# A change to a kernel

A Trainium2 kernel in Tile. Each change is traced through the code before it is run; then its result is given, and at the end why.

## The inputs

From the reference program:

~~~python
D_MODEL = 1024
BATCH = 1
SEQ = 512
DEPTH = 1
CHUNK = 64
BAND_PREV = 8
BAND = (BAND_PREV + 1) * CHUNK
REL_CLIP = 256
N_REL = REL_CLIP + CHUNK
W_A = D_MODEL // 2
HEAD_A = 64
H_A = W_A // HEAD_A
W_B = D_MODEL // 2
HEAD_B = 64
H_B = W_B // HEAD_B
DECAY_LORA = 64
A_LORA = 64
GATE_LORA = 128
D_FF = 4 * D_MODEL
ATT_COLS = 3 * W_A
RWKV_COLS = 3 * W_B + DECAY_LORA + A_LORA + GATE_LORA
GATE_COLS = 2 * D_MODEL
IN_COLS = ATT_COLS + RWKV_COLS + GATE_COLS
RMS_EPS = 1e-6
GN_EPS = HEAD_B * 1e-5
NEG_INF = -1e30
DEPTH_2 = 2
N_EVEN = (DEPTH_2 + 1) // 2
N_ODD = DEPTH_2 // 2
MIX_WIDTH = D_MODEL
HALF = MIX_WIDTH // 2
ML_HEADS = 4
ML_HD = HALF // ML_HEADS
ML_CHUNK = 64
FOX_HEADS = 8
FOX_HD = HALF // FOX_HEADS
FOX_QBLOCK = 128
SSM_HEADDIM = 64
SSM_HEADS = HALF // SSM_HEADDIM
SSM_GROUPS = 2
SSM_HPG = SSM_HEADS // SSM_GROUPS
SSM_STATE = 128
SSM_CONV = 4
SSM_CHUNK = 128
SSM_CONV_CH = HALF + 2 * SSM_GROUPS * SSM_STATE
POOL_WINDOWS = (2, 4, 8, 16)
FFN_CONV = 3
def setup_inputs(seed=0):
    out = dict(first_inputs(seed))
    for name, value in second_inputs(seed + 1).items():
        if name != "x":
            out[name + "_2"] = value
    return out
def setup_inputs(seed=0):
    import zlib
    import numpy as np
    out = dict(_drawn_inputs(seed))
    spreads = {}
    factors = {'ev_ml_norm_2': 8.0,
     'od_conv_b_2': 8.0,
     'od_d_skip_2': 8.0,
     'od_ssm_norm_2': 8.0,
     'od_pool_b_2': 8.0,
     'od_pool_scale_2': 2.824,
     'ffn_conv_b_2': 6.562}
    for name, (base, spread) in spreads.items():
        noise = np.random.default_rng([zlib.crc32(name.encode()), seed]).standard_normal(out[name].shape)
        drawn = base * np.exp(spread * noise) if base else spread * noise
        out[name] = __import__('jax').numpy.asarray(drawn.astype(out[name].dtype))
    for name, factor in factors.items():
        out[name] = (out[name] * factor).astype(out[name].dtype)
    return out
~~~

## The kernel

This version passes the check below. Parts that the changes do not touch are left out, as marked.

~~~python
import math
from contextlib import ExitStack
import numpy as np
import concourse.bass as bass
import concourse.tile as tile
from concourse import mybir
F32 = mybir.dt.float32
F32R = mybir.dt.float32r
BF16 = mybir.dt.bfloat16
AF = mybir.ActivationFunctionType
ALU = mybir.AluOpType
PSUM = bass.MemoryType.PSUM
D = 1024
S = 512
NT = 4
KD = 8
FF1 = 4096
FF2 = 2816
ALPHA = math.sqrt(2.0)
E05 = math.exp(-0.5)
NEG = -1e30
U2 = 18
_COLS = [
# ... lines 24 to 29 left out
COL, NPAR = {}, 0
# ... lines 31 to 33 left out
_ROWS = [
# ... lines 35 to 39 left out
ROW, NROW = {}, 0
# ... lines 41 to 43 left out
_CST = [
# ... lines 45 to 47 left out
CST, NCST = {}, 0
# ... lines 49 to 51 left out
def _constants():
    c = np.zeros((128, NCST), np.float32)
    def put(n, a):
        c[: a.shape[0], CST[n] : CST[n] + a.shape[1]] = a
# ... lines 56 to 59 left out
    half = np.concatenate([(s < t) * 1.0, (s <= t) * 1.0], 1)
    put("gmask", np.tile(np.concatenate([half, half], 0), (1, 2)))
# ... lines 62 to 69 left out
    rc = np.zeros((128, 64))
    for g, w in enumerate((2, 4, 8, 16)):
        rc[:, g * 16 : g * 16 + 16] = 1.0 / np.minimum(np.arange(16) + 1, w)
    put("rcnt", rc)
# ... lines 74 to 77 left out
class Builder:
    def __init__(self, tc, A, dbg=None):
        self.tc, self.nc, self.A = tc, tc.nc, A
        self.dbg = dbg or {}
        self.n = 0
        self.first = {}
    def nm(self, s):
        self.n += 1
        return f"{s}_{self.n}"
    def pool(self, es, name, bufs=1, psum=False, side=None):
        kw = {"space": PSUM} if psum else {}
        if side:
            kw["side"] = side
        return es.enter_context(self.tc.tile_pool(name=name, bufs=bufs, reuse_waits="tile", **kw))
    def wchunk(self, src, a, b, lo_eng=None):
        nc = self.nc
        raw = self.wp.tile([128, 1024], F32, tag="raw", bufs=2, name=self.nm("raw"))
        nc.sync.dma_start(raw.rearrange("p (a b) -> p a b", a=a), src)
        hi = self.wp.tile([128, 1024], F32R, tag="whi", bufs=2, name=self.nm("whi"))
        lo = self.wp.tile([128, 1024], F32R, tag="wlo", bufs=2, name=self.nm("wlo"))
        nc.scalar.activation(hi, raw, AF.Copy)
        (lo_eng or nc.vector).tensor_tensor(lo, raw, hi.bitcast(F32), op=ALU.subtract)
        return hi.rearrange("p (a b) -> p a b", a=a), lo.rearrange("p (a b) -> p a b", a=a)
    def dense_A(self, xk, w, col0, pp, tag="mm", nf=2, half=None, ps=None, lo_eng=None):
        nc = self.nc
        K = len(xk)
        kc = 8 // nf
        if ps is None:
            ps = [pp.tile([128, 512], F32, tag=tag, name=self.nm("psA")) for _ in range(nf)]
        cs = slice(0, 512) if half is None else slice(half * 256, half * 256 + 256)
        for k0 in range(0, K, kc):
            hi, lo = self.wchunk(w[k0 * 128 : (k0 + kc) * 128, col0 : col0 + nf * 128].rearrange("(k p) c -> p k c", p=128), kc, nf * 128, lo_eng)
            for f in range(nf):
                fs = slice(f * 128, f * 128 + 128)
                for a, wt in ((0, hi), (1, hi), (0, lo)):
                    for k in range(kc):
                        first = k0 == 0 and k == 0 and a == 0 and wt is hi
                        i = nc.tensor.matmul(
                            ps[f][:, cs], wt[:, k, fs], xk[k0 + k][a][:, cs],
                            start=first and half != 1,
                            stop=(k0 + kc >= K and k == kc - 1 and wt is lo), skip_group_check=half is not None,
                        )
                        if first and half == 0:
                            self.first[id(ps[f])] = i
                        elif first and half == 1:
                            self.order(self.first.pop(id(ps[f])), i)
        return ps
    def dense_A_start(self, xk, specs):
        ps = [self.dense_A(xk, *sp, half=0, lo_eng=self.nc.gpsimd) for sp in specs]
        for p, sp in zip(ps, specs):
            self.dense_A(xk, *sp, half=1, ps=p, lo_eng=self.nc.gpsimd)
        return ps
    def dense_B(self, xk, w, col0, pp, tag="mm", width=512, toks=(0, 1, 2, 3), lo_eng=None):
        nc = self.nc
        K = len(xk)
        kc = 1024 // width
        if width == 512:
            ps = {t: pp.tile([128, 512], F32, tag=tag, name=self.nm("psB")) for t in toks}
        else:
            two = [pp.tile([128, 512], F32, tag=tag, name=self.nm("psB")) for _ in range(2)]
            ps = {t: two[t // 2][:, (t % 2) * 256 : (t % 2) * 256 + 256] for t in toks}
        for k0 in range(0, K, kc):
            hi, lo = self.wchunk(
                w[k0 * 128 : (k0 + kc) * 128, col0 : col0 + width].rearrange("(k p) c -> p k c", p=128), kc, width, lo_eng)
            for a, wt in ((0, hi), (1, hi), (0, lo)):
                for k in range(kc):
                    for t in toks:
                        first = k0 == 0 and k == 0 and a == 0 and wt is hi
                        if width == 256:
                            first = first and t % 2 == 0
                        nc.tensor.matmul(
                            ps[t], xk[k0 + k][a][:, t * 128 : t * 128 + 128], wt[:, k, :],
                            start=first, stop=(k0 + kc >= K and k == kc - 1 and wt is lo), skip_group_check=(width == 256),
                        )
        return ps
    def close_B(self, xk, w, pp, add, post):
        ps = self.dense_B(xk, w, 0, pp)
        for t in range(4):
            add(t, 0, ps[t])
        for toks in ((0, 1), (2, 3)):
            ps = self.dense_B(xk, w, 512, pp, toks=toks, lo_eng=self.nc.gpsimd)
            for t in toks:
                add(t, 1, ps[t])
                post(t)
    def split(self, src, hi, lo, lo_eng=None):
        nc = self.nc
        nc.scalar.activation(hi, src, AF.Copy)
        (lo_eng or nc.vector).tensor_tensor(lo, src, hi.bitcast(F32), op=ALU.subtract)
    def xpair(self, pool, n, tag, bufs=1):
        hi = pool.tile([128, n, 512], F32R, tag=tag + "h", bufs=bufs, name=self.nm(tag + "h"))
        lo = pool.tile([128, n, 512], F32R, tag=tag + "l", bufs=bufs, name=self.nm(tag + "l"))
        return hi, lo
    @staticmethod
    def klist(pair, n=None):
        hi, lo = pair
        return [(hi[:, k, :], lo[:, k, :]) for k in range(n or hi.shape[1])]
    def to_T(self, xn, n, pair, t, pp, tag, k0=0):
        nc = self.nc
        hi, lo = pair
        for q in range(0, n, 4):
            m = min(4, n - q)
            ps = pp.tile([128, 512], F32, tag=tag, name=self.nm("psT"))
            for j in range(m):
                nc.tensor.transpose(ps[:, j * 128 : j * 128 + 128], xn[:, (q + j) * 128 : (q + j + 1) * 128], self.ident)
            v = ps.rearrange("p (j c) -> p j c", j=4)[:, 0:m, :]
            self.split(v, hi[:, k0 + q : k0 + q + m, t * 128 : t * 128 + 128], lo[:, k0 + q : k0 + q + m, t * 128 : t * 128 + 128])
    def brow(self, pool, name, n=1024, bufs=1):
        g = pool.tile([128, n], F32, tag="row_" + name, bufs=bufs, name=self.nm(name))
        src = self.A["rows"]
        self.nc.gpsimd.dma_start(g, bass.AP(tensor=src.tensor, offset=src.offset + ROW[name], ap=[[0, 128], [1, n]]))
        return g
    def stat(self, n):
        return self.sp.tile([128, n], F32, tag=f"st{n}", bufs=8, name=self.nm("st"))
    def rsqrt(self, out, src, n, scale, eps):
        nc = self.nc
        nc.vector.tensor_scalar(out, src, scale, eps, op0=ALU.mult, op1=ALU.add)
        nc.gpsimd.tensor_tensor(out, out, self.mhalf[:, 0:n], op=ALU.pow)
    def rms_n(self, xs, g, out, tmp):
        nc = self.nc
        ss = self.stat(2)
        for j in range(2):
            self.sq_half(xs[j], tmp[:, j * 512 : j * 512 + 512], ss, j)
        self.rms_apply(xs, ss, g, out)
    def sq_half(self, x, junk, ss, j):
        self.nc.scalar.activation(junk, x, AF.Square, accum_out=ss[:, j : j + 1])
    def rms_apply(self, xs, ss, g, out):
        nc = self.nc
        r = self.stat(1)
        nc.vector.tensor_tensor(r, ss[:, 0:1], ss[:, 1:2], op=ALU.add)
        self.rsqrt(r, r, 1, 1.0 / D, 1e-6)
        for j in range(2):
            js = slice(j * 512, j * 512 + 512)
            nc.vector.scalar_tensor_tensor(out[:, js], xs[j], r, g[:, js], op0=ALU.mult, op1=ALU.mult)
    def ln_apply(self, x, st, g, b):
        nc = self.nc
        mv = self.stat(2)
        nc.vector.bn_aggr(mv, st)
        r = self.stat(1)
        self.rsqrt(r, mv[:, 1:2], 1, 1.0, 1e-5)
        for j in range(2):
            js = slice(j * 512, j * 512 + 512)
            nc.vector.scalar_tensor_tensor(x[:, js], x[:, js], mv[:, 0:1], g[:, js], op0=ALU.subtract, op1=ALU.mult)
            nc.vector.scalar_tensor_tensor(x[:, js], x[:, js], r, b[:, js], op0=ALU.mult, op1=ALU.add)
    def p(self, name, j=0, n=1):
        c = COL[name] + j
        return self.par[:, c : c + n]
    def c(self, name, n):
        o = CST[name]
        return self.cst[:, o : o + n]
    def build(self, stop=None):
        tc, nc, A = self.tc, self.nc, self.A
        with ExitStack() as es:
# ... lines 230 to 233 left out
            self.cst = self.cp.tile([128, NCST], F32, name="cst")
            self.par = self.cp.tile([128, NPAR], F32, name="par")
# ... lines 236 to 238 left out
            self.mhalf = self.cp.tile([128, 8], F32, name="mhalf")
# ... lines 240 to 262 left out
    def finish(self):
        for t in range(4):
            self.nc.sync.dma_start(self.A["out"][t * 128 : t * 128 + 128, :], self.xN[:, t, :])
        self.xn_es.close()
    def block1_in(self):
        nc, A = self.nc, self.A
        self.xT = self.xpair(self.xp, KD, "xT")
        with ExitStack() as es:
# ... lines 271 to 273 left out
            for t in range(4):
                x = ld.tile([128, 1024], F32, tag="x", bufs=2, name=self.nm("x"))
                nc.sync.dma_start(x, A["x"][t * 128 : t * 128 + 128, :])
                tmp = ld.tile([128, 1024], F32, tag="h", bufs=2, name=self.nm("h"))
                h = ld.tile([128, 1024], F32, tag="h2", bufs=2, name=self.nm("h2"))
                self.rms_n([x[:, 0:512], x[:, 512:1024]], g, h, tmp)
                self.to_T(h, 8, self.xT, t, pp, "t", 0)
    def block1_mix(self, es, stop):
        nc, A = self.nc, self.A
        w_in = A["w_in"]
        xk = self.klist(self.xT)
        yp = self.pool(es, "y1")
        self.ya = [yp.tile([128, 512], F32, name=f"ya{i}") for i in range(4)]
        self.yb = [yp.tile([128, 512], F32, name=f"yb{i}") for i in range(4)]
        ps_es = ExitStack()
        mm = self.mm = self.pool(ps_es, "psmm", 2, psum=True)
        self.ax = self.pool(ps_es, "psax", 2, psum=True)
        self.ch = self.pool(ps_es, "psch", 1, psum=True)
# ... lines 292 to 299 left out
        dr = rw_es.enter_context(self.tc.tile_pool(name="rwd", bufs=1, space=bass.MemoryType.DRAM))
        self.minv = [[dr.tile([4, 4, 2, 64, 64], F32, name=f"{n}{i}") for n in ("mD", "tD", "ttD")] for i in range(2)]
        z = rp.tile([128, 1024], F32, tag="u4", bufs=9, name="zero")
# ... lines 303 to 306 left out
        def derive(name, src, n, s1, s2):
            d[name] = dp.tile([128, n], F32, name="d_" + name)
            nc.vector.tensor_scalar(d[name], self.p(src, 0, n), s1, s2, op0=ALU.mult, op1=ALU.add)
# ... lines 310 to 313 left out
        d["c1"] = dp.tile([128, 2], F32, name="d_c1")
        nc.vector.memset(d["c1"][:, 0:1], 8.0 * math.log(2.0))
        nc.vector.memset(d["c1"][:, 1:2], 64e-5)
        lora = self.lora = dp.tile([128, 2, 512], F32, name="lora")
# ... lines 318 to 320 left out
        lw = self.lw = dp.tile([128, 2, 512], F32, name="lw")
        ps = self.dense_A(xk, w_in, 3072, mm)
        for f in range(2):
            sh = rp.tile([128, 512], F32, tag="u2", bufs=U2, name=self.nm("sh"))
# ... lines 325 to 331 left out
        self.after = None
# ... lines 333 to 341 left out
        hb = gp.tile([128, 16], F32, name="hb")
# ... lines 343 to 345 left out
        def gate_pair(fp):
            for j in range(2):
                ps = self.dense_A(xk, w_in, 3328 + j * 1024 + fp * 256, mm)
                row = []
                for f in range(2):
                    gt = gp.tile([128, 512], F32, tag="gate", bufs=13, name=self.nm("gate"))
                    ft = j * 8 + fp * 2 + f
                    nc.scalar.activation(gt, ps[f], AF.Tanh, scale=0.5, bias=hb[:, ft : ft + 1])
                    nc.vector.tensor_scalar(gt, gt, 0.5, 0.5, op0=ALU.mult, op1=ALU.add)
                    row.append(gt)
                self.gates.append(row)
        self.gate_pair = gate_pair
        for fp in range(3):
# ... lines 359 to 366 left out
    def block1_out(self, es):
        nc, A = self.nc, self.A
        mm = self.mm
        xk = self.klist(self.xT)
        self.xn_es = ExitStack()
        self.xN = self.pool(self.xn_es, "xn", side="right").tile([128, 4, 1024], F32, name="xN")
        for t in range(4):
            nc.gpsimd.dma_start(self.xN[:, t, :], A["x"][t * 128 : t * 128 + 128, :])
        with ExitStack() as es2:
# ... lines 376 to 384 left out
            for fp in range(4):
# ... lines 386 to 392 left out
                for f in range(2):
                    nc.vector.tensor_tensor(gts[0][f], gts[0][f], gts[1][f], op=ALU.add)
                    self.split(gts[0][f], mg[0][:, fp * 2 + f, :], mg[1][:, fp * 2 + f, :])
            self.ps_es.close()
            m_es.close()
            self.g_es.close()
            np_ = self.pool(es2, "norm")
            g1 = self.brow(np_, "post_mix_g")
            g2 = self.brow(np_, "pre_ffn_g")
            pp = self.pool(es2, "psB", 8, psum=True)
            self.xT = self.xpair(self.xp, KD, "xT")
            u = np_.tile([128, 4, 1024], F32, name="u")
            ss = [self.sp.tile([128, 2], F32, name=self.nm("ss")) for _ in range(4)]
            junk = np_.tile([128, 1024], F32, name="junk")
            def add(t, j, ps):
                us = u[:, t, j * 512 : j * 512 + 512]
                nc.scalar.activation(us, ps, AF.Copy)
                self.sq_half(us, junk[:, j * 512 : j * 512 + 512], ss[t], j)
            def post(t):
                h2 = lambda a: [a[:, 0:512], a[:, 512:1024]]
                self.rms_apply(h2(u[:, t, :]), ss[t], g1, u[:, t, :])
                nc.vector.tensor_tensor(self.xN[:, t, :], self.xN[:, t, :], u[:, t, :], op=ALU.add)
                self.rms_n(h2(self.xN[:, t, :]), g2, u[:, t, :], junk)
                self.to_T(u[:, t, :], 8, self.xT, t, pp, "mm", 0)
            self.close_B(self.klist(mg), A["w_out"], pp, add, post)
    def block1_ffn(self):
        nc, A = self.nc, self.A
        xk = self.klist(self.xT)
        with ExitStack() as es:
            hp = self.pool(es, "hid")
            pp = self.pool(es, "psF", 8, psum=True)
            g1 = self.brow(hp, "post_ffn_g")
            u = hp.tile([128, 4, 1024], F32, name="u")
            ss = [self.sp.tile([128, 2], F32, name=self.nm("ss")) for _ in range(4)]
            junk = hp.tile([128, 1024], F32, name="junk")
            early = self.dense_A_start(xk, [(A["w_up"], fp * 256, pp, "mm", 2) for fp in range(2)])
            for half in range(2):
                hid = self.xpair(hp, 16, "hid")
                for fp in range(8):
                    if half == 0 and fp < 2:
                        ps = early[fp]
                    else:
                        ps = self.dense_A(xk, A["w_up"], half * 2048 + fp * 256, pp)
                    for f in range(2):
                        k = fp * 2 + f
                        r = hp.tile([128, 512], F32, tag="r", bufs=3, name=self.nm("r"))
                        nc.scalar.activation(r, ps[f], AF.Relu)
                        nc.scalar.activation(hid[0][:, k, :], r, AF.Square)
                        nc.vector.tensor_tensor(r, r, r, op=ALU.mult)
                        nc.vector.tensor_tensor(hid[1][:, k, :], r, hid[0][:, k, :].bitcast(F32), op=ALU.subtract)
                w = A["w_down"][half * 2048 : half * 2048 + 2048, :]
                if half == 0:
                    for j in range(2):
                        ps = self.dense_B(self.klist(hid), w, j * 512, pp)
                        for t in range(4):
                            nc.scalar.activation(u[:, t, j * 512 : j * 512 + 512], ps[t], AF.Copy)
            self.xT = self.xpair(self.xp, KD, "xT")
            def add(t, j, ps):
                us = u[:, t, j * 512 : j * 512 + 512]
                nc.vector.tensor_tensor(us, ps, us, op=ALU.add)
                self.sq_half(us, junk[:, j * 512 : j * 512 + 512], ss[t], j)
            def post(t):
                self.rms_apply([u[:, t, 0:512], u[:, t, 512:1024]], ss[t], g1, u[:, t, :])
                nc.vector.tensor_tensor(self.xN[:, t, :], self.xN[:, t, :], u[:, t, :], op=ALU.add)
                self.to_T(self.xN[:, t, :], 8, self.xT, t, pp, "mm", 0)
            self.close_B(self.klist(hid), w, pp, add, post)
    def close_ln(self, xk, w, gn, bn, np_, pp, last=False, added=False):
        nc = self.nc
        g, b = self.brow(np_, gn), self.brow(np_, bn)
        if not last:
            self.xT = self.xpair(self.xp, KD, "xT")
        st = [self.sp.tile([128, 2, 6], F32, tag="bnst", bufs=8, name=self.nm("bnst")) for _ in range(4)]
        def add(t, j, ps):
            xs = self.xN[:, t, j * 512 : j * 512 + 512]
            if added:
                nc.vector.tensor_tensor(xs, ps, xs, op=ALU.add)
            else:
                nc.vector.scalar_tensor_tensor(xs, xs, ALPHA, ps, op0=ALU.mult, op1=ALU.add)
            nc.vector.bn_stats(st[t][:, j, :], xs)
        def post(t):
            self.ln_apply(self.xN[:, t, :], st[t], g, b)
            if not last:
                self.to_T(self.xN[:, t, :], 8, self.xT, t, pp, "mm", 0)
            else:
                nc.sync.dma_start(self.A["out"][t * 128 : t * 128 + 128, :], self.xN[:, t, :])
        self.close_B(xk, w, pp, add, post)
    def conv_ffn(self, l):
        nc, A = self.nc, self.A
        xk = self.klist(self.xT)
        up, dn = A[f"fup{l}"], A[f"fdn{l}"]
        with ExitStack() as es:
            hp = self.pool(es, "hid")
            pp = self.pool(es, "psF", 8, psum=True)
            f0 = 0
            early = self.dense_A_start(xk, [(up, j * FF2, pp, "mm", 2) for j in range(2)])
            for half, nf in enumerate((12, 10)):
                hid = self.xpair(hp, 12, "hid")
                for fp in range(nf // 2):
                    vs = []
                    for j in range(2):
                        if f0 + fp == 0:
                            ps = early[j]
                        else:
                            ps = self.dense_A(xk, up, j * FF2 + (f0 + fp * 2) * 128, pp)
                        for f in range(2):
                            ft = j * 22 + f0 + fp * 2 + f
                            v = hp.tile([128, 512], F32, tag="v", bufs=6, name=self.nm("v"))
                            nc.scalar.activation(v, ps[f], AF.Identity, scale=self.p(f"fcw{l}", 88 + ft), bias=self.p(f"fcb{l}", ft))
                            for tap, sh in ((1, 1), (0, 2)):
                                nc.vector.scalar_tensor_tensor(v[:, sh:], ps[f][:, : 512 - sh], self.p(f"fcw{l}", tap * 44 + ft), v[:, sh:], op0=ALU.mult, op1=ALU.add)
                            if j == 1:
                                nc.scalar.activation(v, v, AF.Silu)
                            vs.append(v)
                    for f in range(2):
                        k = fp * 2 + f
                        nc.vector.tensor_tensor(vs[f], vs[f], vs[2 + f], op=ALU.mult)
                        self.split(vs[f], hid[0][:, k, :], hid[1][:, k, :])
                kl = self.klist(hid, nf)
                w = dn[f0 * 128 : (f0 + nf) * 128, :]
                if half == 0:
                    for j in range(2):
                        ps = self.dense_B(kl, w, j * 512, pp)
                        for t in range(4):
                            xs = self.xN[:, t, j * 512 : j * 512 + 512]
                            nc.vector.scalar_tensor_tensor(xs, xs, ALPHA, ps[t], op0=ALU.mult, op1=ALU.add)
                else:
                    self.close_ln(kl, w, f"ln2_g{l}", f"ln2_b{l}", hp, pp, last=(l == 1), added=True)
                f0 += nf
    def log1pexp_neg_abs(self, out, u):
        nc = self.nc
        nc.scalar.activation(out, u, AF.Abs)
        nc.scalar.activation(out, out, AF.Exp, scale=-1.0)
        nc.scalar.activation(out, out, AF.Ln, bias=1.0)
    def layer0(self):
        nc, A = self.nc, self.A
        xk = self.klist(self.xT)
        W = A["ev_w_in"]
        with ExitStack() as es:
            yp = self.pool(es, "y2")
            y = self.xpair(yp, 8, "y2")
            with ExitStack() as es2:
                lp = self.pool(es2, "l0")
                dr = es2.enter_context(self.tc.tile_pool(name="l0d", bufs=1, space=bass.MemoryType.DRAM))
# ... lines 536 to 538 left out
                sel = lp.tile([32, 8, 128], F32, name="sel")
                nc.gpsimd.dma_start(sel, A["sel"])
                one = lp.tile([64, 512], F32, name="one")
                nc.gpsimd.memset(one, 1.0)
                ps = self.dense_A(xk, A["ev_wg"], 0, mm, nf=1)[0]
                gu = lp.tile([128, 512], F32, name="gu")
                nc.scalar.activation(gu, ps, AF.Identity, bias=self.p("b_gate"))
                F = lp.tile([64, 512], F32, name="F")
# ... lines 547 to 549 left out
                nF = lp.tile([64, 512], F32, name="nF")
                nc.vector.tensor_scalar(nF[32:64, :], F[32:64, :], -1.0, None, op0=ALU.mult)
                fd = dr.tile([8, 512], F32, name="fd")
                nc.gpsimd.dma_start(fd, nF[32:40, :])
                cr = lp.tile([32, 512], F32, name="cr")
# ... lines 555 to 557 left out
                M = lp.tile([32, 512], F32, name="M")
                nc.vector.tensor_tensor_scan(M, one[0:32, :], cr, 0.0, op0=ALU.mult, op1=ALU.max)
                em = lp.tile([32, 512], F32, name="em")
# ... lines 561 to 563 left out
                pc = self.ax.tile([128, 512], F32, tag="ax", name=self.nm("pc"))
# ... lines 565 to 568 left out
                col = lp.tile([128, 4, 64], F32, name="col")
                nc.vector.tensor_copy(col, pc[:, 0:256].rearrange("p (t c) -> p t c", t=4))
                QS = 128.0 ** -0.5
                bq = lp.tile([128, 8], F32, name="bq")
                nc.vector.tensor_scalar(bq[:, 0:4], self.p("b_mq", 0, 4), QS, None, op0=ALU.mult)
                nc.vector.tensor_scalar(bq[:, 4:8], self.p("b_fq", 0, 4), 0.125, None, op0=ALU.mult)
                def featT(col0, tag, half, scale, bias):
                    out = []
                    ps = self.dense_A(xk, W, col0 + half * 256, mm)
                    for f in range(2):
                        t = lp.tile([128, 512], F32, tag=tag, bufs=4, name=self.nm(tag))
                        ft = half * 2 + f
                        nc.scalar.activation(t, ps[f], AF.Identity, scale=scale, bias=bias(ft))
                        out.append(t)
                    return out
# ... lines 584 to 586 left out
                mv = [lp.tile([128, 4, 132], F32, name=self.nm("mv")) for _ in range(4)]
# ... lines 588 to 597 left out
                og = [lp.tile([128, 512], F32, name=self.nm("og")) for _ in range(4)]
# ... lines 599 to 608 left out
                idb = lp.tile([128, 128], BF16, name="idb")
                nc.vector.tensor_copy(idb, self.ident)
                cm = lp.tile([128, 128], BF16, name="cm")
                nc.gpsimd.memset(cm, 0.0)
                nc.gpsimd.affine_select(out=cm, in_=cm, pattern=[[-1, 128]], base=0, channel_multiplier=1, compare_op=ALU.is_ge, fill=NEG)
                def fbias(h):
                    b = lp.tile([128, 512], F32, tag="fb", bufs=2, name=self.nm("fb"))
                    nc.gpsimd.dma_start(b, bass.AP(tensor=fd.tensor, offset=fd.offset + h * 512, ap=[[0, 128], [1, 512]]))
                    return lambda t: b[:, 0 : 128 * (t + 1)]
                bf = self.brow(lp, "b_fv", 512)
                for hf in range(2):
                    fq = featT(2056, "q", hf, 0.125, lambda f: bq[:, 4 + f : 5 + f])
                    fk = featT(2568, "k", hf, 1.0, lambda f: self.p("b_fk", f))
                    fv = lp.tile([128, 4, 256], F32, tag="fv", bufs=1, name=self.nm("fv"))
# ... lines 623 to 625 left out
                    os_ = [lp.tile([128, 4, 128], F32, tag="o", bufs=2, name=self.nm("o")) for _ in range(2)]
# ... lines 627 to 636 left out
    def rows_to_T(self, o, hi, lo=None, f32=None):
        nc = self.nc
        ps = self.at.tile([128, 512], F32, tag="ax", name=self.nm("psr"))
        for t in range(4):
            nc.tensor.transpose(ps[:, t * 128 : t * 128 + 128], o[:, t, :], self.ident)
        if f32 is not None:
            nc.scalar.activation(f32, ps, AF.Copy)
        else:
            self.split(ps, hi, lo)
    def mlstm_head(self, h, lp, q, k, mv, og, M, sel, col, y):
        nc, ax = self.nc, self.ax
        pM = ax.tile([128, 512], F32, tag="ax", name=self.nm("pM"))
        nc.tensor.matmul(pM, sel[:, h, :], M, start=True, stop=True)
        po = [self.po.tile([128, 2, 132], F32, tag="po", name=self.nm("pho")) for _ in range(2)]
        for j in range(4):
            n = 512 - 128 * j
            w = lp.tile([128, 512], F32, tag="w", bufs=2, name=self.nm("w"))
# ... lines 654 to 656 left out
            ps = ax.tile([128, 512], F32, tag="ax", name=self.nm("pqk"))
# ... lines 658 to 662 left out
        o = lp.tile([128, 4, 128], F32, tag="ho", bufs=2, name=self.nm("ho"))
# ... lines 664 to 669 left out
        st = self.sp.tile([128, 4, 6], F32, tag="mst", bufs=2, name=self.nm("mst"))
        mvr = self.sp.tile([128, 4, 2], F32, tag="mmv", bufs=2, name=self.nm("mmv"))
# ... lines 672 to 683 left out
    def layer1(self):
        nc, A = self.nc, self.A
        xk = self.klist(self.xT)
        W = A["od_w_in"]
        with ExitStack() as es:
            yp = self.pool(es, "y3")
            y = self.xpair(yp, 8, "y3")
            with ExitStack() as es2:
# ... lines 692 to 695 left out
                sel = lp.tile([32, 8, 128], F32, name="sel")
                nc.gpsimd.dma_start(sel, A["sel"])
                one = lp.tile([32, 512], F32, name="one")
                nc.gpsimd.memset(one, 1.0)
                ps = self.dense_A(xk, A["od_wg"], 0, mm, nf=1)[0]
                dt = lp.tile([32, 512], F32, name="dt")
                nc.scalar.activation(dt, ps[0:32, :], AF.Identity, bias=self.p("dt_bias")[0:32])
                ep = lp.tile([32, 512], F32, name="ep")
                self.log1pexp_neg_abs(ep, dt)
                nc.vector.scalar_tensor_tensor(dt, dt, 0.0, ep, op0=ALU.max, op1=ALU.add)
                ea = lp.tile([32, 1], F32, name="ea")
                nc.scalar.activation(ea, self.p("a_log")[0:32], AF.Exp)
                nc.vector.tensor_scalar(ep, dt, ea, -1.0, op0=ALU.mult, op1=ALU.mult)
                cs = lp.tile([32, 512], F32, name="cs")
                nc.vector.tensor_tensor_scan(cs, one, ep, 0.0, op0=ALU.mult, op1=ALU.add)
                pc = ax.tile([128, 512], F32, tag="ax", name=self.nm("pc"))
# ... lines 712 to 715 left out
                col = lp.tile([128, 4, 64], F32, name="col")
                nc.vector.tensor_copy(col, pc[:, 0:256].rearrange("p (t c) -> p t c", t=4))
                xbc = []
                for fp in range(4):
                    ps = self.dense_A(xk, W, 512 + fp * 256, mm)
                    for f in range(2):
                        ft = fp * 2 + f
                        v = lp.tile([128, 512], F32, name=self.nm("xbc"))
# ... lines 724 to 730 left out
                for t in range(4):
                    ps = ax.tile([128, 512], F32, tag="ax", name=self.nm("pxn"))
                    for f in range(4):
                        nc.tensor.transpose(ps[:, f * 128 : f * 128 + 128], xbc[f][:, t * 128 : t * 128 + 128], self.ident)
                    a = lp.tile([128, 512], F32, name=self.nm("xdt"))
                    b = lp.tile([128, 512], F32, name=self.nm("xd"))
# ... lines 737 to 741 left out
                zs = [lp.tile([128, 512], F32, name=self.nm("zs")) for _ in range(4)]
# ... lines 743 to 747 left out
                for h in range(8):
                    g = h // 4
                    if h % 4 == 0:
                        cb = []
                        for j in range(4):
                            n = 512 - 128 * j
                            ps = ax.tile([128, 512], F32, tag="ax", name=self.nm("pcb"))
                            nc.tensor.matmul(ps[:, 0:n], xbc[4 + g][:, 128 * j : 128 * j + 128], xbc[6 + g][:, 128 * j : 512], start=True, stop=True)
                            t_ = lp.tile([128, 512], F32, tag="cb", bufs=5, name=self.nm("cb"))
                            nc.scalar.activation(t_[:, 0:n], ps[:, 0:n], AF.Copy)
                            cb.append(t_)
                    pb = ax.tile([128, 512], F32, tag="ax", name=self.nm("pbc"))
                    nc.tensor.matmul(pb, sel[:, h, :], cs, start=True, stop=True)
                    po = self.po.tile([128, 4, 64], F32, tag="po", name=self.nm("pho"))
                    for j in range(4):
                        n = 512 - 128 * j
                        w = lp.tile([128, 512], F32, tag="w", bufs=3, name=self.nm("w"))
# ... lines 765 to 782 left out
                pbs = lp.tile([128, 4], F32, name="pbs")
                nc.vector.tensor_tensor(pbs, self.p("pool_b", 0, 4), self.p("pool_s", 0, 4), op=ALU.mult)
                pw = lp.tile([128, 4, 128], F32, name="pw")
                nc.gpsimd.dma_start(pw, A["pool_w"].rearrange("g c d -> c g d"))
                for fp in range(2):
                    ps = self.dense_A(xk, W, 1544 + fp * 256, mm)
                    for f in range(2):
                        g = fp * 2 + f
                        wdw = 2 << g
                        u = lp.tile([128, 512], F32, tag="pu", bufs=2, name=self.nm("pu"))
                        nc.scalar.activation(u, ps[f], AF.Copy)
                        s = u
                        for lv in range(g + 1):
                            sh = 1 << lv
                            s2 = lp.tile([128, 512], F32, tag="psum", bufs=3, name=self.nm("ps2"))
# ... lines 798 to 800 left out
                        a = lp.tile([128, 512], F32, tag="pa", bufs=2, name=self.nm("pa"))
# ... lines 802 to 804 left out
                        pg = ax.tile([128, 512], F32, tag="ax", name=self.nm("ppg"))
# ... lines 806 to 812 left out
    def order(self, a, b):
        i = mybir.DependencyInfo(mybir.DependencyClass.NoSync, mybir.DependencyReason.SCHED_ONLY)
        self.tc.add_manual_dep(b.ins, a.ins.name, i, reason="order")
    def shift(self, ps, out, j):
        nc = self.nc
        nc.scalar.activation(out, ps, AF.Copy, scale=self.der["omu"][:, j : j + 1])
        nc.vector.scalar_tensor_tensor(
            out[:, 1:512], ps[:, 0:511], self.p("shift_mu", j), out[:, 1:512], op0=ALU.mult, op1=ALU.add)
    def axt(self, half, name):
        self.nax += 1
        pool = self.ax if half == 0 or self.nax % 2 else self.ax2
        return pool.tile([128, 512], F32, tag="ax", name=name)
    def cht(self, half, name):
        self.nch += 1
        pool = self.ch if half == 0 or self.nch % 2 else self.ch2
        return pool.tile([128, 512], F32, tag="ch", name=name)
    def rwkv_half(self, half, xk, rp):
        nc, A, d = self.nc, self.A, self.der
        mm = self.mm
        w_in = A["w_in"]
        def big(tag):
            return rp.tile([128, 512], F32, tag="u2", bufs=U2, name=self.nm(tag))
        def big4(tag):
            return rp.tile([128, 1024], F32, tag="u4", bufs=9, name=self.nm(tag))
        rkv = []
        for j, base in enumerate((1536, 2048, 2560)):
            ps = self.dense_A(xk, w_in, base + half * 256, mm)
            row = []
            for f in range(2):
                t = rp.tile([128, 512], F32, tag="rkv" + str(j), bufs=2, name=self.nm("rkv"))
# ... lines 843 to 863 left out
        for f in range(2):
# ... lines 865 to 871 left out
            L = big("L")
# ... lines 873 to 909 left out
            eLC = rp.tile([128, 8, 1], F32, tag="eLC", bufs=4, name=self.nm("eLC"))
# ... lines 911 to 916 left out
        KBE = [kbe2[c // 2][:, (c % 2) * 256 : (c % 2) * 256 + 256] for c in range(8)]
        VW = [vw2[c // 2][:, (c % 2) * 256 : (c % 2) * 256 + 256] for c in range(8)]
# ... lines 919 to 933 left out
        G = [big4("G").rearrange("p (c x) -> p c x", c=8) for _ in range(4)]
# ... lines 935 to 957 left out
        def blk(d, b):
            return bass.AP(tensor=d.tensor, offset=d.offset + b * 1040, ap=[[4096, 32], [64, 16], [1, 16]])
# ... lines 960 to 970 left out
        for d_, src in ((ttD, TbT), (tD, Tb)):
# ... lines 972 to 979 left out
        TT = []
# ... lines 981 to 984 left out
            def mats():
                for hp in range(2):
                    for cp in range(4):
                        for e in range(2):
                            yield hp, cp, 2 * cp + e, hf(e)
            def products(lhs, rhs):
                ps = self.axt(half, self.nm("psi"))
                pv = ps.rearrange("p (h c x) -> p h c x", h=2, c=4)
                for hp, cp, c, ws in mats():
                    nc.tensor.matmul(pv[ws, hp, cp, :], lhs(hp, cp, c, ws), rhs[ws, hp, cp, :], start=True, stop=True)
                return flat(pv)
# ... lines 996 to 1005 left out
        St = [rp.tile([128, 2, 128], F32, tag="S", bufs=3, name=self.nm("S")) for _ in range(3)]
# ... lines 1007 to 1012 left out
        def nv(c):
            ws = slice(64, 128) if c % 2 == 0 else slice(0, 64)
            pc = self.cht(half, self.nm("psu"))
            for h in range(4):
                nc.tensor.matmul(pc[ws, h * 64 : h * 64 + 64], G[h][:, c, 0:64], VW[c][:, h * 64 : h * 64 + 64],
                                 start=(h == 0), stop=(c == 0), skip_group_check=True)
            return pc
        pc = nv(0)
        for c in range(8):
# ... lines 1022 to 1027 left out
            U = rp.tile([128, 256], F32, tag="U", bufs=2, name=self.nm("U"))
# ... lines 1029 to 1081 left out
    def attention1(self, xk, ap):
        nc, A = self.nc, self.A
        mm = self.mm
        w_in = A["w_in"]
        E = A["relE"]
        def rbias(h):
            b = ap.tile([128, 512], F32, tag="relb", bufs=2, name=self.nm("relb"))
            nc.gpsimd.dma_start(b, E[h])
            nc.gpsimd.memset(b[0:64, 448:512], NEG)
            return lambda t: b[:, 384 - 128 * t : 512]
        for hf in range(2):
            qk = []
            for base, sc in ((0, 0.125), (512, 1.0)):
                ps = self.dense_A(xk, w_in, base + hf * 256, mm)
                row = []
                for f in range(2):
                    t = ap.tile([128, 512], F32, tag=f"qk{base}", bufs=2, name=self.nm("qk"))
# ... lines 1099 to 1101 left out
            v = ap.tile([128, 4, 256], F32, tag="v", bufs=1, name=self.nm("v"))
# ... lines 1103 to 1105 left out
            o = [ap.tile([128, 4, 128], F32, tag="o", bufs=2, name=self.nm("o")) for _ in range(2)]
# ... lines 1107 to 1111 left out
    def attention_head(self, ap, q, k, v, h, o, biasf, cmask):
        nc, ax = self.nc, self.at
        hs = slice((h % 2) * 64, (h % 2) * 64 + 64)
        sm = ap.tile([128, 8], F32, tag="sm", bufs=2, name=self.nm("sm"))
        po = self.po.tile([128, 4, 64], F32, tag="po", name=self.nm("pso"))
        for t in range(4):
            n = 128 * (t + 1)
            ps = ax.tile([128, 512], F32, tag="ax", name=self.nm("pss"))
# ... lines 1120 to 1122 left out
            sb = ap.tile([128, 512], F32, tag="sb", bufs=2, name=self.nm("sb"))
# ... lines 1124 to 1126 left out
            pt = ax.tile([128, 512], F32, tag="ax", name=self.nm("pspt"))
            for j in range(t + 1):
                nc.tensor.transpose(pt[:, j * 128 : j * 128 + 128], sb[:, j * 128 : j * 128 + 128], self.ident)
            pT = ap.tile([128, 512], F32, tag="pT", bufs=2, name=self.nm("pT"))
# ... lines 1131 to 1143 left out
    def colpack(v):
        v = v.reshape(-1)
        if v.shape[0] < 128:
            v = np.concatenate([v, np.zeros(128 - v.shape[0], v.dtype)])
        return v.reshape(-1, 128).T
# ... lines 1149 to 1187 left out
def kernel(**inputs):
    import concourse.bacc as _bacc
    from concourse.bass_utils import run_bass_kernel_spmd as _run
    arrays = _lay_out(inputs)
    nc = _bacc.Bacc("TRN2", target_bir_lowering=False, num_devices=1)
    A = {n: nc.dram_tensor(n, v.shape, mybir.dt.from_np(v.dtype), kind="ExternalInput").ap() for n, v in arrays.items()}
    A["out"] = nc.dram_tensor("out", (S, D), F32, kind="ExternalOutput").ap()
    with tile.TileContext(nc) as tc:
        Builder(tc, A).build()
    r = _run(nc, [arrays], core_ids=[0])
    return r.results[0]["out"].reshape(1, S, D)
~~~

## The check

Each version is built for the chip and then run in the instruction-level simulator with its race detector on. The run must end, and the outputs must be finite and agree with the reference within bounds. A version can fail by a data race, a semaphore race, a deadlock, NaN or inf, wrong values, a read of memory that it has not written, or a refusal by the build. The simulator fills memory that was never written with NaN and refuses most reads of bytes that still belong to an earlier tile. Tile gives a tile its slot at its first write; tiles of one tag take their slots in the order in which the code first writes them, while other ready work may be reordered; a deadlock over slots is found when the kernel is built. The race detector takes semaphore waits and drains, with what follows from them, as order. Queue order serves between TensorE's matmuls and transposes, except in the row-tile case below; on another engine it does not order a compute instruction's write after an earlier compute instruction's read, whatever the distance. It also counts as data races, when nothing orders them, two engines on one PSUM bank and 32-partition quadrant, reads included; two matmuls from different row tiles of one tiling mode into one bank and quadrant; and two Pool instructions in which different Q7 cores both read or both write the same 16 partitions, the cores being counted from each operand's start partition. A wait on an engine's compute instruction covers its earlier compute instructions. Most reads of SBUF or PSUM bytes last written under another tensor's name are refused, padding included.

## Change 1, to the kernel above

~~~diff
--- before.py
+++ after.py
@@ -89,16 +89,23 @@
         if side:
             kw["side"] = side
         return es.enter_context(self.tc.tile_pool(name=name, bufs=bufs, reuse_waits="tile", **kw))
-    def wchunk(self, src, a, b, lo_eng=None):
+    def wchunk(self, src, a, b, keep=None):
         nc = self.nc
         raw = self.wp.tile([128, 1024], F32, tag="raw", bufs=2, name=self.nm("raw"))
         nc.sync.dma_start(raw.rearrange("p (a b) -> p a b", a=a), src)
-        hi = self.wp.tile([128, 1024], F32R, tag="whi", bufs=2, name=self.nm("whi"))
-        lo = self.wp.tile([128, 1024], F32R, tag="wlo", bufs=2, name=self.nm("wlo"))
+        pool, bufs = keep or (self.wp, 2)
+        hi = pool.tile([128, 1024], F32R, tag="whi", bufs=bufs, name=self.nm("whi"))
+        lo = pool.tile([128, 1024], F32R, tag="wlo", bufs=bufs, name=self.nm("wlo"))
         nc.scalar.activation(hi, raw, AF.Copy)
-        (lo_eng or nc.vector).tensor_tensor(lo, raw, hi.bitcast(F32), op=ALU.subtract)
+        nc.vector.tensor_tensor(lo, raw, hi.bitcast(F32), op=ALU.subtract)
         return hi.rearrange("p (a b) -> p a b", a=a), lo.rearrange("p (a b) -> p a b", a=a)
-    def dense_A(self, xk, w, col0, pp, tag="mm", nf=2, half=None, ps=None, lo_eng=None):
+    def chunk_A(self, w, col0, nf, k0, keep=None):
+        kc = 8 // nf
+        return self.wchunk(w[k0 * 128 : (k0 + kc) * 128, col0 : col0 + nf * 128].rearrange("(k p) c -> p k c", p=128), kc, nf * 128, keep)
+    def chunk_B(self, w, col0, width, k0, keep=None):
+        kc = 1024 // width
+        return self.wchunk(w[k0 * 128 : (k0 + kc) * 128, col0 : col0 + width].rearrange("(k p) c -> p k c", p=128), kc, width, keep)
+    def dense_A(self, xk, w, col0, pp, tag="mm", nf=2, half=None, ps=None, chunks=None):
         nc = self.nc
         K = len(xk)
         kc = 8 // nf
@@ -106,7 +113,7 @@
             ps = [pp.tile([128, 512], F32, tag=tag, name=self.nm("psA")) for _ in range(nf)]
         cs = slice(0, 512) if half is None else slice(half * 256, half * 256 + 256)
         for k0 in range(0, K, kc):
-            hi, lo = self.wchunk(w[k0 * 128 : (k0 + kc) * 128, col0 : col0 + nf * 128].rearrange("(k p) c -> p k c", p=128), kc, nf * 128, lo_eng)
+            hi, lo = chunks[k0 // kc] if chunks else self.chunk_A(w, col0, nf, k0)
             for f in range(nf):
                 fs = slice(f * 128, f * 128 + 128)
                 for a, wt in ((0, hi), (1, hi), (0, lo)):
@@ -122,12 +129,14 @@
                         elif first and half == 1:
                             self.order(self.first.pop(id(ps[f])), i)
         return ps
-    def dense_A_start(self, xk, specs):
-        ps = [self.dense_A(xk, *sp, half=0, lo_eng=self.nc.gpsimd) for sp in specs]
-        for p, sp in zip(ps, specs):
-            self.dense_A(xk, *sp, half=1, ps=p, lo_eng=self.nc.gpsimd)
+    def dense_A_start(self, xk, specs, pool):
+        K = len(xk)
+        ch = [[self.chunk_A(sp[0], sp[1], sp[4], k0, (pool, 5)) for k0 in range(0, K, 8 // sp[4])] for sp in specs]
+        ps = [self.dense_A(xk, *sp, half=0, chunks=c) for sp, c in zip(specs, ch)]
+        for p, sp, c in zip(ps, specs, ch):
+            self.dense_A(xk, *sp, half=1, ps=p, chunks=c)
         return ps
-    def dense_B(self, xk, w, col0, pp, tag="mm", width=512, toks=(0, 1, 2, 3), lo_eng=None):
+    def dense_B(self, xk, w, col0, pp, tag="mm", width=512, toks=(0, 1, 2, 3), chunks=None):
         nc = self.nc
         K = len(xk)
         kc = 1024 // width
@@ -137,8 +146,7 @@
             two = [pp.tile([128, 512], F32, tag=tag, name=self.nm("psB")) for _ in range(2)]
             ps = {t: two[t // 2][:, (t % 2) * 256 : (t % 2) * 256 + 256] for t in toks}
         for k0 in range(0, K, kc):
-            hi, lo = self.wchunk(
-                w[k0 * 128 : (k0 + kc) * 128, col0 : col0 + width].rearrange("(k p) c -> p k c", p=128), kc, width, lo_eng)
+            hi, lo = chunks[k0 // kc] if chunks else self.chunk_B(w, col0, width, k0)
             for a, wt in ((0, hi), (1, hi), (0, lo)):
                 for k in range(kc):
                     for t in toks:
@@ -150,15 +158,16 @@
                             start=first, stop=(k0 + kc >= K and k == kc - 1 and wt is lo), skip_group_check=(width == 256),
                         )
         return ps
-    def close_B(self, xk, w, pp, add, post):
+    def close_B(self, xk, w, pp, add, post, pool):
         ps = self.dense_B(xk, w, 0, pp)
         for t in range(4):
             add(t, 0, ps[t])
-        for toks in ((0, 1), (2, 3)):
-            ps = self.dense_B(xk, w, 512, pp, toks=toks, lo_eng=self.nc.gpsimd)
-            for t in toks:
-                add(t, 1, ps[t])
-                post(t)
+        n = len(xk) // 2
+        ch = [self.chunk_B(w, 512, 512, 2 * k, (pool, 5)) for k in range(n)]
+        for t in range(4):
+            ps = self.dense_B(xk, w, 512, pp, toks=(t,), chunks=ch)
+            add(t, 1, ps[t])
+            post(t)
     def split(self, src, hi, lo, lo_eng=None):
         nc = self.nc
         nc.scalar.activation(hi, src, AF.Copy)
@@ -414,7 +423,7 @@
                 nc.vector.tensor_tensor(self.xN[:, t, :], self.xN[:, t, :], u[:, t, :], op=ALU.add)
                 self.rms_n(h2(self.xN[:, t, :]), g2, u[:, t, :], junk)
                 self.to_T(u[:, t, :], 8, self.xT, t, pp, "mm", 0)
-            self.close_B(self.klist(mg), A["w_out"], pp, add, post)
+            self.close_B(self.klist(mg), A["w_out"], pp, add, post, np_)
     def block1_ffn(self):
         nc, A = self.nc, self.A
         xk = self.klist(self.xT)
@@ -425,27 +434,33 @@
             u = hp.tile([128, 4, 1024], F32, name="u")
             ss = [self.sp.tile([128, 2], F32, name=self.nm("ss")) for _ in range(4)]
             junk = hp.tile([128, 1024], F32, name="junk")
-            early = self.dense_A_start(xk, [(A["w_up"], fp * 256, pp, "mm", 2) for fp in range(2)])
-            for half in range(2):
-                hid = self.xpair(hp, 16, "hid")
-                for fp in range(8):
-                    if half == 0 and fp < 2:
+            early = self.dense_A_start(xk, [(A["w_up"], fp * 256, pp, "mm", 2) for fp in range(2)], hp)
+            f0 = 0
+            for stage, nf in enumerate((12, 10, 10)):
+                hid = self.xpair(hp, 12, "hid")
+                for fp in range(nf // 2):
+                    if f0 == 0 and fp < 2:
                         ps = early[fp]
                     else:
-                        ps = self.dense_A(xk, A["w_up"], half * 2048 + fp * 256, pp)
+                        ps = self.dense_A(xk, A["w_up"], (f0 + fp * 2) * 128, pp)
                     for f in range(2):
                         k = fp * 2 + f
-                        r = hp.tile([128, 512], F32, tag="r", bufs=3, name=self.nm("r"))
+                        r = hp.tile([128, 512], F32, tag="r", bufs=2, name=self.nm("r"))
                         nc.scalar.activation(r, ps[f], AF.Relu)
                         nc.scalar.activation(hid[0][:, k, :], r, AF.Square)
                         nc.vector.tensor_tensor(r, r, r, op=ALU.mult)
                         nc.vector.tensor_tensor(hid[1][:, k, :], r, hid[0][:, k, :].bitcast(F32), op=ALU.subtract)
-                w = A["w_down"][half * 2048 : half * 2048 + 2048, :]
-                if half == 0:
+                w = A["w_down"][f0 * 128 : (f0 + nf) * 128, :]
+                f0 += nf
+                if stage < 2:
                     for j in range(2):
-                        ps = self.dense_B(self.klist(hid), w, j * 512, pp)
+                        ps = self.dense_B(self.klist(hid, nf), w, j * 512, pp)
                         for t in range(4):
-                            nc.scalar.activation(u[:, t, j * 512 : j * 512 + 512], ps[t], AF.Copy)
+                            us = u[:, t, j * 512 : j * 512 + 512]
+                            if stage == 0:
+                                nc.scalar.activation(us, ps[t], AF.Copy)
+                            else:
+                                nc.vector.tensor_tensor(us, ps[t], us, op=ALU.add)
             self.xT = self.xpair(self.xp, KD, "xT")
             def add(t, j, ps):
                 us = u[:, t, j * 512 : j * 512 + 512]
@@ -455,7 +470,7 @@
                 self.rms_apply([u[:, t, 0:512], u[:, t, 512:1024]], ss[t], g1, u[:, t, :])
                 nc.vector.tensor_tensor(self.xN[:, t, :], self.xN[:, t, :], u[:, t, :], op=ALU.add)
                 self.to_T(self.xN[:, t, :], 8, self.xT, t, pp, "mm", 0)
-            self.close_B(self.klist(hid), w, pp, add, post)
+            self.close_B(self.klist(hid, nf), w, pp, add, post, hp)
     def close_ln(self, xk, w, gn, bn, np_, pp, last=False, added=False):
         nc = self.nc
         g, b = self.brow(np_, gn), self.brow(np_, bn)
@@ -475,7 +490,7 @@
                 self.to_T(self.xN[:, t, :], 8, self.xT, t, pp, "mm", 0)
             else:
                 nc.sync.dma_start(self.A["out"][t * 128 : t * 128 + 128, :], self.xN[:, t, :])
-        self.close_B(xk, w, pp, add, post)
+        self.close_B(xk, w, pp, add, post, np_)
     def conv_ffn(self, l):
         nc, A = self.nc, self.A
         xk = self.klist(self.xT)
@@ -484,7 +499,7 @@
             hp = self.pool(es, "hid")
             pp = self.pool(es, "psF", 8, psum=True)
             f0 = 0
-            early = self.dense_A_start(xk, [(up, j * FF2, pp, "mm", 2) for j in range(2)])
+            early = self.dense_A_start(xk, [(up, j * FF2, pp, "mm", 2) for j in range(2)], hp)
             for half, nf in enumerate((12, 10)):
                 hid = self.xpair(hp, 12, "hid")
                 for fp in range(nf // 2):
~~~

### Trace

1. The hunks, in order.
- `wchunk`: drops `lo_eng`, adds `keep`; `whi`/`wlo` may come from a caller's pool with its own `bufs`; `lo` is always made on VectorE.
- `chunk_A`, `chunk_B`: new helpers holding the weight slices.
- `dense_A`: takes `chunks`.
- `dense_A_start`: loads chunks once into `(pool, 5)` and uses them for both halves.
- `dense_B`: takes `chunks`.
- `close_B`: new `pool`; second column half loads all chunks, then runs one token tile at a time.
- `block1_out`: passes `np_`.
- `block1_ffn`: two stages of 16 become 12, 10, 10; `hid` shrinks to 12; `r` has 2 slots; a middle stage accumulates into `u`.
- `close_ln`, `conv_ffn`: pass `np_` and `hp`.

2. `wchunk` first. `raw` keeps 2 slots in `wp`, is written whole by DMA and read by ScalarE (`hi`) and VectorE (`lo`). `hi` and `lo` are [128,1024], all 1024 columns written, under their own names. VectorE reads two SBUF tensors starting at partition 0 and writes SBUF, so the differing-quadrant clause of the Trainium skill page "VectorE: DVE Perf Modes" is not met. The old default was already VectorE. The writes are legal and complete.

3. Chunk helpers against the old slices. `chunk_A` with `nf=2`: `kc=4`, rows k0*128 to (k0+4)*128, 256 columns, viewed as 4x256 = 1024. With `nf=1`: 8x128 = 1024. `chunk_B` with width 512: `kc=2`, 2x512 = 1024; width 256 gives 4x256. All equal the removed expressions.

4. Does `dense_A_start` index right? A spec is `(A["w_up"], fp * 256, pp, "mm", 2)`, so `sp[0]` is the weight, `sp[1]` the column, `sp[4]` = 2. With K=8, k0 is 0, 4: two chunks per spec, four in all, against 5 slots. In `dense_A`, `chunks[k0 // kc]` is index 0, then 1. All four are alive until the half=1 matmuls; no fifth tile is wanted before then. No slot wait can close a cycle here.

5. Does sharing chunks disturb the accumulation flags? Half 0 writes columns 0:256, its first matmul with `start=True`; half 1 writes 256:512 with `start` false. The Trainium skill page "PSUM — Partial Sum Buffer" says `first_mm` clears bits over the whole 2 KiB bank, so half 1 must follow that clear. `self.order(self.first.pop(id(ps[f])), i)` still ties the two firsts, and both run on TensorE, where matmuls complete in program order. Half 1's later matmuls hit the same bytes as its first. The list `ps` keeps the tiles alive, so the `id` keys stay unique. The bits are right.

6. Now `close_B`. `dense_B(xk, w, 0, pp)` gives four banks, each read by `add(t, 0, ...)`. Then `n = len(xk) // 2`: 8 inputs give 4 chunks, 10 give 5. `chunk_B(w, 512, 512, 2 * k)` starts at rows 0, 256, ..., 1024 for K=10; the last ends at row 1280 = 10*128, the height of `w`. `dense_B` walks k0 = 0, 2, 4, 6, 8 and takes indices 0 to 4. Each trip has one bank, `start` at k0=0, k=0 and the first product, `stop` at the last. `ps[t]` is keyed by t, as `add` expects.

7. Can five live chunks deadlock? They are all read until t=3, in exactly 5 slots. In `block1_ffn` and `conv_ffn` tag `whi` in `hp` was first used by four early chunks; the closing five come next in code order. The first takes the free slot, the others wait for early matmuls, finished well before in dependency terms. `raw` slots are freed by `hi` and `lo` of the earlier chunk. Nothing the chunks wait on depends on `dense_B` of the close.

8. PSUM slots in the close: tag "mm", 8 slots. Where `post` calls `to_T`, trip t takes one tile for the matmul and two for `to_T` (8 transposes, 4 per tile); 4 + 3*4 = 16 first writes in code order. Each tile is read by `add` or `split` and released without needing a later tile of the tag. No cycle. The new `xT` in one slot waits for the old one's readers, all earlier in code.

9. `block1_ffn` stages. f0 = 0, 12, 22; hidden widths 12+10+10 = 32 tiles = 4096. Columns `(f0 + fp * 2) * 128`: stage 0, fp=0 gives 0 and fp=1 gives 256, matching the early specs. Stage 1 starts at 1536; the last trip, f0=22 and fp=4, gives 3840 to 4096. Is `w` cut before f0 advances? Yes: `w = A["w_down"][f0 * 128 : (f0 + nf) * 128, :]` precedes `f0 += nf`. Slices are rows 0:1536, 1536:2816, 2816:4096.

10. Are the unused two `hid` slices read in the 10-wide stages? `self.klist(hid, nf)` limits the list to 10, both in the loop and in the close, where `nf` is 10. K=10 with kc=2 divides evenly. Unwritten slices 10 and 11 are never read.

11. Does `u` accumulate correctly? Stage 0 copies into it, stage 1 adds `ps[t]` with one PSUM operand (legal for VectorE), stage 2 adds through `add`. Each read of `us` follows a write under that name. `hid` has one slot; stage 1's first write waits for stage 0's `dense_B`, earlier in code. With two `r` slots, each `r` is used up by Square, multiply and subtract before a third is needed; no cycle.

12. Space in `block1_ffn`, bytes per partition: `hid` 2*12*2048 = 49152; row 4096; `u` 16384; `junk` 4096; `r` 2*2048 = 4096; chunks 5*2*4096 = 40960; sum 118784. `wp`: 6*4096 = 24576. `xT` 32768, `xN` 16384. Total 192512, 188 KiB. Against 208 KiB, 20 KiB remain for `cst`, `par`, `sp` and any pool opened in hidden lines of `build`. The printed constants (mask 256 columns, `rcnt` 64) are about a KiB; the full sum cannot be formed, since NCST and NPAR are left out. `conv_ffn`: 49152 + `v` 12288 + rows 8192 + 40960 = 110592, smaller. `block1_out`: rows 8192, `u` 16384, `junk` 4096, chunks 40960 = 69632, plus `mg`, `wp`, `xT`, `xN` and perhaps `y1` (16384), again about 188 KiB; its pool lines are partly left out. No overflow is shown.

13. Moving early chunks from `wp` to `hp` reuses space of closed pools. `reuse_waits="tile"` makes the first write wait for the old tiles' readers, all earlier in code; `hi` and `lo` are written whole before any read, so no stale bytes are met.

14. Leftover callers: every printed call of `dense_A`, `dense_B`, `close_B` and `dense_A_start` matches the new signatures. Hidden calls in `block1_mix`, `layer0` and others cannot be read. `split` keeps its own `lo_eng`.

15. No fault is left on the printed lines. The riskiest new access is the read of five kept chunks across four token passes; `(pool, 5)` with n at most 5 closes it. The remaining risk is the unformed space total. The forecast is a pass.

Verdict before the run: it passes the check (chance of passing: 86 in 100).

### Result

The version passed the check.

## Why change 1 passed

A near version was refused by the build:

~~~text
AssertionError: In a pool, same tags must have the same bufs, align_bytes and offset, but bufs 5 != 4 or align_bytes 32 != 32 or offset None != None for whi
  line 474, in block1_ffn: self.close_B(self.klist(hid, nf), w, pp, add, post, hp)
  line 167, in close_B: ch = [self.chunk_B(w, 512, 512, 2 * k, (pool, n)) for k in range(n)]
  line 107, in chunk_B: return self.wchunk(w[k0 * 128 : (k0 + kc) * 128, col0 : col0 + width].rearrange("(k p) c -> p k c", p=128), kc, width, keep)
  line 97, in wchunk: hi = pool.tile([128, 1024], F32R, tag="whi", bufs=bufs, name=self.nm("whi"))
~~~

From that version to this one:

~~~diff
--- before.py
+++ after.py
@@ -132,6 +132,5 @@
     def dense_A_start(self, xk, specs, pool):
         K = len(xk)
-        n = sum(K * sp[4] // 8 for sp in specs)
-        ch = [[self.chunk_A(sp[0], sp[1], sp[4], k0, (pool, n)) for k0 in range(0, K, 8 // sp[4])] for sp in specs]
+        ch = [[self.chunk_A(sp[0], sp[1], sp[4], k0, (pool, 5)) for k0 in range(0, K, 8 // sp[4])] for sp in specs]
         ps = [self.dense_A(xk, *sp, half=0, chunks=c) for sp, c in zip(specs, ch)]
         for p, sp, c in zip(ps, specs, ch):
@@ -165,5 +164,5 @@
             add(t, 0, ps[t])
         n = len(xk) // 2
-        ch = [self.chunk_B(w, 512, 512, 2 * k, (pool, n)) for k in range(n)]
+        ch = [self.chunk_B(w, 512, 512, 2 * k, (pool, 5)) for k in range(n)]
         for t in range(4):
             ps = self.dense_B(xk, w, 512, pp, toks=(t,), chunks=ch)
~~~

The weak spot is tag "whi"/"wlo" in one pool requested from two places. In `block1_ffn`, `hp` goes to both `dense_A_start` and `close_B`. The first makes two chunks for each of two specs, so 4. The second makes `n = len(xk) // 2` chunks from `self.klist(hid, nf)` with nf = 10, so 5.

The deciding rule comes from the message: "In a pool, same tags must have the same bufs". The near version sized each request by its own count: `n = sum(K * sp[4] // 8 for sp in specs)` is 8*2//8 = 2 per spec, 4 in all, and the close then asked for 5. Hence "bufs 5 != 4" for whi.

This version writes `(pool, 5)` in both places, so the requests agree. Five also covers the larger need: `close_B` reads all its chunks again on each of four token trips, so all must stay resident, and 5 slots hold 5. In `block1_out` the close needs 4 of the 5.

`conv_ffn` has the same pair on its `hp` (4 early, and 10 // 2 = 5 at the close), so the near version's mismatch would likely arise there too; not run, since the build stopped in `block1_ffn`.

On a chip. No chip run of this version is shown, and a pass in the simulator leaves that open.

The trace in hindsight. The forecast was right. Step 15 decided it: "`(pool, 5)` with n at most 5 closes it", resting on the counts in steps 4 and 6 (4 early chunks, 4 or 5 at the close). That answers whether the chunks fit, but no step asked whether two requests for one tag in one pool must name the same `bufs`, the rule the near version broke. Step 7 saw that tag `whi` in `hp` serves both uses and stopped at slots. The last sentence of step 7 holds only for the second-half `dense_B`: through `raw` and the `whi`/`wlo` slots of `wp`, the kept chunks do wait for matmuls of the first `dense_B` of the close, which is earlier in code and closes no cycle. Step 12 left the space total open, step 13 leaned on unprinted pools, and step 14 left the hidden calls unread; the pass settles that the kernel fits and that the unseen calls match the new signatures.

To carry over. When a change lets two helpers draw the same tag from one caller's pool, compare the `bufs` each passes on every call path, and check that the shared number covers the larger count of tiles held live.
